# A change to a kernel

A Trainium2 kernel in raw Bass for eight cores. Each change is traced through the code before it is run; then its result is given, and at the end why.

## The inputs

From the reference program:

~~~python
D_MODEL = 1024
BATCH = 16
SEQ = 2048
DEPTH = 1
HEAD_DIM = 64
HEADS_PER_GROUP = 8
DILATED_GROUPS = ((128, 1), (512, 4), (2048, 16))
N_ATTN_HEADS = HEADS_PER_GROUP * len(DILATED_GROUPS)
ATTN_QKV_WIDTH = N_ATTN_HEADS * HEAD_DIM
ATTN_OUT_WIDTH = HEADS_PER_GROUP * HEAD_DIM
N_FOURIER_GROUPS = 4
FOURIER_GROUP_DIM = 128
FOURIER_WIDTH = N_FOURIER_GROUPS * FOURIER_GROUP_DIM
D_FF = 4 * D_MODEL
NUM_BUCKETS = 32
REL_MAX_DISTANCE = 1024
Q_OFF = 0
K_OFF = Q_OFF + ATTN_QKV_WIDTH
V_OFF = K_OFF + ATTN_QKV_WIDTH
F_OFF = V_OFF + ATTN_QKV_WIDTH
GA_OFF = F_OFF + FOURIER_WIDTH
GF_OFF = GA_OFF + D_MODEL
IN_WIDTH = GF_OFF + D_MODEL
DEEPNORM_ALPHA = (2 * DEPTH) ** 0.25
DEEPNORM_BETA = (8 * DEPTH) ** -0.25
LN_EPS = 1e-5
NEG_INF = -1e30
def setup_inputs(seed: int = 0) -> dict:
    key = jax.random.key(seed)
    ks = jax.random.split(key, 16)
    f32 = jnp.float32
    nrm = lambda k, shape, scale: jax.random.normal(k, shape, f32) * scale
    return {
        "x": nrm(ks[0], (BATCH, SEQ, D_MODEL), 1.0),
        "rel_bias": nrm(ks[1], (NUM_BUCKETS, N_ATTN_HEADS), 0.1),
        "w_in": nrm(ks[2], (DEPTH, D_MODEL, IN_WIDTH), D_MODEL ** -0.5),
        "w_fourier_out": nrm(ks[3], (DEPTH, FOURIER_WIDTH, D_MODEL), DEEPNORM_BETA * FOURIER_WIDTH ** -0.5),
        "w_attn_out": nrm(ks[4], (DEPTH, ATTN_OUT_WIDTH, D_MODEL), DEEPNORM_BETA * ATTN_OUT_WIDTH ** -0.5),
        "w_out": nrm(ks[5], (DEPTH, D_MODEL, D_MODEL), DEEPNORM_BETA * D_MODEL ** -0.5),
        "ln1_g": 1.0 + nrm(ks[6], (DEPTH, D_MODEL), 0.02),
        "ln1_b": nrm(ks[7], (DEPTH, D_MODEL), 0.02),
        "w_up": nrm(ks[8], (DEPTH, D_MODEL, D_FF), D_MODEL ** -0.5),
        "b_up": nrm(ks[9], (DEPTH, D_FF), 0.02),
        "w_down": nrm(ks[10], (DEPTH, D_FF, D_MODEL), DEEPNORM_BETA * D_FF ** -0.5),
        "b_down": nrm(ks[11], (DEPTH, D_MODEL), 0.02),
        "ln2_g": 1.0 + nrm(ks[12], (DEPTH, D_MODEL), 0.02),
        "ln2_b": nrm(ks[13], (DEPTH, D_MODEL), 0.02),
    }
~~~

## The kernel

This version passes the check below. Parts that the changes do not touch are left out, as marked.

~~~python
import numpy as np
import ml_dtypes
import concourse.bass as bass
import concourse.mybir as mybir
from concourse.bass_utils import run_bass_kernel_spmd
F32 = mybir.dt.float32
BF16 = mybir.dt.bfloat16
AF = mybir.ActivationFunctionType
ALU = mybir.AluOpType
NCORES = 8
S = 2048
D = 1024
# ... lines 13 to 29 left out
    __slots__ = ("eng", "fn", "deps", "dma", "sem", "val", "signal", "idx")
class KB:
# ... lines 32 to 42 left out
    def op(self, eng, fn, reads=(), writes=(), dma=False, is_out=False, after=()):
        o = Op()
        o.eng, o.fn, o.dma, o.signal, o.idx = eng, fn, dma, False, self.n
# ... lines 46 to 91 left out
    def emit(self):
# ... lines 93 to 126 left out
        with nc.Block() as block:
            @block.sync
            def _(eng):
                run("sp", eng)
            @block.scalar
            def _(eng):
                run("act", eng)
            @block.vector
            def _(eng):
                run("dve", eng)
            @block.gpsimd
            def _(eng):
                run("pool", eng)
            @block.tensor
            def _(eng):
                run("pe", eng)
class Mem:
# ... lines 144 to 146 left out
    def at(self, name, start, nbytes, nres=1):
# ... lines 148 to 167 left out
    def free(self, *names):
        for nm in names:
            hit = [reg for reg in self.regions if reg[4] == nm and reg[3]]
            assert len(hit) == 1, nm
            hit[0][3] = False
    def view(self, off, dtype, shape, parts=128, p0=0):
# ... lines 174 to 197 left out
def build(debug=None, nseq=NSEQ):
    nc = bass.Bass("TRN2", target_bir_lowering=False)
    kb = KB(nc)
    mem = Mem(nc)
# ... lines 202 to 215 left out
    dft_d = din("dft", [2, 2, 128, 8, 512], BF16)
    c1024_d = din("c1024", [1, S], BF16)
# ... lines 218 to 221 left out
    vecb_d = din("vecb", [128, 5, D])
# ... lines 223 to 228 left out
    bank_free = list(range(8))
    def next_bank():
        i = bank_free.pop(0)
        return banks[i], bres[i]
    def bfree(br):
        i = bres.index(br)
        assert i not in bank_free
        bank_free.append(i)
    cur = [0]
    def const(name, dtype, shape, nres=1):
# ... lines 239 to 247 left out
    alt, alt_r = const("alt", BF16, [2])
    wfc, wfc_r = const("wfc", BF16, [8, 516], nres=8)
# ... lines 250 to 254 left out
    def place(s, name, dtype, shape, off, parts=128, nres=1):
        n = 1
        for s_ in shape:
            n *= s_
        nb = n * (4 if dtype == F32 else 2)
        assert off + nb <= TOT, name
        a = BASE + (off if s % 2 == 0 else TOT - off - nb)
        return mem.view(a, dtype, shape, parts), mem.at(name, a, nb, nres)
    def dma(eng, out, in_, reads=(), writes=(), is_out=False, after=()):
        return kb.op(eng, lambda e: e.dma_start(out=out, in_=in_), reads, writes, dma=True, is_out=is_out, after=after)
# ... lines 265 to 271 left out
    def evac_copy(out, in_, reads, writes, scale=None, eng=None):
        if eng is None:
            eng = ("act", "dve")[evac_rr[0] % 2]
            evac_rr[0] += 1
        if eng == "act":
            if scale is None:
                return kb.op("act", lambda e: e.activation(out=out, in_=in_, func=AF.Copy), reads, writes)
            return kb.op("act", lambda e: e.activation(out=out, in_=in_, func=AF.Copy, scale=scale), reads, writes)
        if scale is None:
            return kb.op("dve", lambda e: e.tensor_copy(out=out, in_=in_), reads, writes)
        return kb.op("dve", lambda e: e.tensor_scalar(out=out, in0=in_, scalar1=scale, scalar2=None, op0=ALU.mult),
                     reads, writes)
    def mm(out, lhsT, rhs, start, stop, reads, writes, skip=False):
        if skip:
            return kb.op("pe", lambda e: e.matmul(out, lhsT, rhs, start=start, stop=stop, skip_group_check=True),
                         reads, writes)
        return kb.op("pe", lambda e: e.matmul(out, lhsT, rhs, start=start, stop=stop), reads, writes)
    class Ring:
        def __init__(self, n, nbuf, load):
            self.n, self.nbuf, self.load, self.nxt = n, nbuf, load, 0
        def need(self, k):
            lim = min(self.n - 1, k + self.nbuf - 1)
            while self.nxt <= lim:
                self.load(self.nxt, self.nxt % self.nbuf)
                self.nxt += 1
# ... lines 297 to 305 left out
    def emit_scratch_casts(n):
        for _ in range(n):
# ... lines 308 to 310 left out
    den_s = nc.dram_tensor("den_s", [1, 2 * S], F32).ap()
    rden_s = nc.dram_tensor("rden_s", [1, 2 * S], F32).ap()
    den_sr = [Res("den_s")]
    rden_sr = [Res("rden_s")]
    class _Stop(Exception):
        pass
# ... lines 317 to 323 stand in the diff
        q = Seq()
        q.xT, q.xT_r = place(s, "xT", BF16, [8, S], 0, nres=5)
        q.wv, q.wv_r = place(s, "wv", BF16, [2, 8, 512], 32768, nres=2)
        q.wqk, q.wqk_r = place(s, "wqk", BF16, [2, 2, 8, 128], 65536, nres=2)
        q.tab, q.tab_r = place(s, "tab", BF16, [3, 1024], 73728, nres=3)
# ... lines 329 to 335 stand in the diff
        q.wv_ring = Ring(3, 2, lambda k, b: dma("pool", q.wv[:, b], wv_d[k], after=q.gate, writes=[q.wv_r[b]]))
        q.tab_ring = Ring(12, 3, load_tab)
        q.jobs = [lambda: q.wv_ring.load(0, 0), lambda: load_x(0, 0, 256, [q.xT_r[0]]),
                  lambda: load_x(0, 256, 512, [q.xT_r[4]]), lambda: load_x(1, 0, 512, [q.xT_r[1]]),
                  lambda: q.wqk_ring.load(0, 0), lambda: load_x(2, 0, 512, [q.xT_r[2]]),
                  lambda: load_x(3, 0, 512, [q.xT_r[3]]), lambda: q.tab_ring.load(0, 0),
# ... lines 342 to 348 left out
    if True:
        def run_seq(s):
            q_ = nxt_q.pop(s)
            xT, xT_r = q_.xT, q_.xT_r
            wv, wv_r, wv_ring = q_.wv, q_.wv_r, q_.wv_ring
            wqk, wqk_r, wqk_ring = q_.wqk, q_.wqk_r, q_.wqk_ring
# ... lines 355 to 363 stand in the diff
            def wfc_steps():
                kb.op("dve", lambda e: e.memset(wfc[:, :, 260:516:64], 0.0), writes=wfc_r)
                for dc in range(8):
                    bk, br = next_bank()
                    for j in range(4):
                        mm(bk[:, j * 128:(j + 1) * 128], wft[:, j, dc * 128:(dc + 1) * 128],
                           ccsc[:, 0:128], j == 0, True, wft_r + ccsc_r, [br], skip=True)
                        if j == 3:
                            def ev(bk=bk, br=br, dc=dc):
                                v = bk[:, :].rearrange("p (j n) -> p j n", j=4)
                                evac_copy(wfc[:, dc, 0:256].rearrange("p (j n) -> p j n", j=4),
                                          v[:, :, 0:64], [br], [wfc_r[dc]], eng="act")
                                evac_copy(wfc[:, dc, 256:260].unsqueeze(2), v[:, :, 64:65], [br], [wfc_r[dc]],
                                          eng="act")
                                evac_copy(wfc[:, dc, 260:516].rearrange("p (j n) -> p j n", j=4)[:, :, 1:64],
                                          v[:, :, 65:128], [br], [wfc_r[dc]], eng="act")
                                bfree(br)
                            late.append(ev)
                        yield
            late = []
# ... lines 384 to 386 left out
            def v_chunk_steps(g, d, nkc, c, eng):
                seg, kc = c // nkc, c % nkc
                t0 = (128 * kc) * d + seg
                if len(bank_free) < 2:
                    run_late()
                bk, br = next_bank()
                for dc in range(8):
                    if d == 1:
                        lhsT = xT[:, dc, t0:t0 + 128]
                        xres = [xT_r[0 if t0 < 256 else 4]] if t0 < 512 else [xT_r[t0 // 512]]
                    elif d == 4:
                        lhsT = xT[:, dc, t0:t0 + 509:4]
                        xres = xr_of(kc)
                    else:
                        lhsT = xT[:, dc, seg:S:16]
                        xres = xT_r
# ... lines 403 to 410 stand in the diff
                        else:
                            late.append(ev)
                    yield
            qk, qk_r = place(s, "qk", BF16, [2, 2, S], 132864, nres=4)
            def proj_block(k, which, tq, eng):
                d = GROUPS[pairs[k][1]][1]
                wb = k % 2
                if len(bank_free) < 2:
                    run_late()
                bk, br = next_bank()
                for dc in range(8):
                    mm(bk[:, :], wqk[:, wb, which, dc, :], xT[:, dc, tq * 512:(tq + 1) * 512],
                       dc == 0, dc == 7, xr_of(tq) + [wqk_r[wb]], [br])
                    if dc == 7:
                        dst = qk[:, wb, which, :].rearrange("p (r l) -> p r l", r=d)[
                            :, :, tq * 512 // d:(tq + 1) * 512 // d]
                        src = bk[:, :].rearrange("p (m r) -> p r m", r=d)
                        def ev(dst=dst, src=src, bk=bk, br=br, which=which):
                            evac_copy(dst, src, [br], [qk_r[wb * 2 + which]],
                                      scale=(0.125 if which == 0 else None), eng=eng)
                            bfree(br)
                        if eng is None:
                            ev()
                        else:
                            late.append(ev)
                    yield
            def run_late():
# ... lines 438 to 444 stand in the diff
                        pass
                    run_late()
                for t2 in ((), (0, 1), (2,), (3,))[tq]:
                    for which in range(2):
                        for _ in proj_block(0, which, t2, None):
                            pass
            if s == 0:
# ... lines 452 to 458 stand in the diff
            acc0, acc0_r = place(s, "acc0", F32, [2, S], 149248, parts=65, nres=2)
# ... lines 460 to 472 stand in the diff
            def norm_dma(pp_):
                acc, acc_r = accs[pp_ % 2]
                dma("sp", den_s, acc[64:65, :, :].rearrange("o e t -> o (e t)"), reads=acc_r, writes=den_sr)
                dma("sp", rd, den_s.rearrange("o (p j) -> (o p) j", j=32), reads=den_sr, writes=rd_r)
            def norm_rec():
                kb.op("dve", lambda e: e.reciprocal(out=rd, in_=rd), rd_r, rd_r)
                dma("sp", rden_s.rearrange("o (p j) -> (o p) j", j=32), rd, reads=rd_r, writes=rden_sr)
                dma("sp", rbc.rearrange("p e t -> p (e t)"), rden_s.to_broadcast([64, 2 * S]), reads=rden_sr, writes=rbc_r)
# ... lines 481 to 493 stand in the diff
                wqk_ring.need(k)
                for which in range(2):
                    for tq in range(4):
                        for _ in proj_block(k, which, tq, eng):
                            yield
            def v_steps(g, eng=None):
                d = GROUPS[g][1]
                wv_ring.need(g)
                ones_col(g)
# ... lines 503 to 508 stand in the diff
                        yield
# ... lines 510 to 530 stand in the diff
                        kT = qk[b0:b0 + 64, wb, 1, :]
                        qkres = [qk_r[wb * 2], qk_r[wb * 2 + 1]]
                        visits = []
                        for c in range(16):
                            seg, kc = c // nkc, c % nkc
                            qa, qb = max(0, 128 * kc - 64), min(L, 128 * kc + 192)
# ... lines 537 to 541 left out
                            visits.append((c, seg * L + qa, qb - qa, j0, bank_i, bcol))
# ... lines 543 to 575 left out
                        for (c, q0, w, j0, bank_i, bcol) in visits:
                            pos = q0
                            while pos < q0 + w:
                                ot = pos // 512
                                end = min(q0 + w, (ot + 1) * 512)
                                pieces.append((bank_i, c, ot, pos, end, bcol + pos - q0))
                                total[ot] += 1
                                pos = end
                        queue = []
                        cur = [0, 0, None]
                        def emit_pv(bi, pb, pend):
                            for pc in pieces:
                                if pc[0] == bi:
                                    queue.append(pc + (pb,))
                            while cur[0] < 4:
                                ot = cur[0]
                                ready = [pc for pc in queue if pc[2] == ot]
                                if not ready:
                                    break
                                for pc in ready:
                                    queue.remove(pc)
                                    (b_, c, o_, pos, end, pcol, pb_) = pc
                                    if cur[2] is None:
                                        if not bank_free:
# ... lines 600 to 625 stand in the diff
                                pend.append(merge)
                                cur[0] += 1
                                cur[1], cur[2] = 0, None
                        return nb, emit_qk, emit_exp, emit_pv
                    heads = [make_head(0), make_head(1)]
                    items = [(hd, bi) for bi in range(heads[0][0]) for hd in heads]
                    def qk_pair(ii):
                        gens = [it[0][1](it[1]) for it in items[ii:ii + 2]]
# ... lines 634 to 636 left out
                                    gens.remove(gn)
                    qk_pair(0)
                    dense = dense_for(pair_i)
                    per = NDENSE[pair_i] // len(items)
# ... lines 641 to 648 stand in the diff
                        pb = pt_cnt[0] % 5
                        pt_cnt[0] += 1
                        it[0][2](it[1], pb)
                        for fn in late:
                            fn()
                        late.clear()
                        for mfn in pend:
                            mfn()
# ... lines 657 to 669 stand in the diff
                            next(dense, None)
                        if last is not None:
                            last[0][0][3](last[0][1], last[1], pend)
                        last = (it, pb)
                    for _ in dense:
                        pass
                    for fn in late:
                        fn()
                    late.clear()
                    last[0][0][3](last[0][1], last[1], pend)
                    for mfn in pend:
                        mfn()
                    if s == 0 and pair_i == 3:
# ... lines 683 to 770 stand in the diff
                    evac_copy(psb[:, sb_, :], pb[m][0][:, :], [pb[m][1]], [psb_r[sb_]], eng="act")
                    bfree(pb[m][1])
                for m in range(2):
                    sb_ = 2 * kt + m
# ... lines 775 to 802 stand in the diff
            wout, wout_r = place(s, "wout", BF16, [8, D], 151552)
            wup, wup_r = place(s, "wup", BF16, [2, 8, 512], 102400, nres=2)
            dma("sp", wout, wout_s, reads=wout_sr, writes=wout_r)
# ... lines 806 to 826 stand in the diff
            def ln_fin(sb):
                kb.op("dve", lambda e: e.bn_aggr(
                    out=st[:, sb, 12:14], in_=st[:, sb, 0:12].rearrange("p (a b) -> p a b", a=2)),
                    [st_r[sb]], [st_r[sb]])
                kb.op("dve", lambda e: e.tensor_scalar(
                    out=st[:, sb, 13:14], in0=st[:, sb, 13:14], scalar1=EPS, scalar2=None, op0=ALU.add),
# ... lines 833 to 836 left out
            def nbias(sb):
                kb.op("dve", lambda e: e.scalar_tensor_tensor(
                    out=st[:, sb, 15:16], in0=st[:, sb, 12:13], scalar=-1.0, in1=st[:, sb, 14:15],
                    op0=ALU.mult, op1=ALU.mult), [st_r[sb]], [st_r[sb]])
# ... lines 841 to 892 left out
            def ln2_norm(tq, sub, w):
# ... lines 894 to 907 left out
                kb.op("pool", lambda e: e.tensor_tensor(
                    out=R[:, w:1024], in0=R[:, w:1024], in1=vecb[:, VG2, w:1024], op=ALU.mult),
                    [Rr[0], vecb_r[VG2]], Rr)
                kb.op("pool", lambda e: e.tensor_tensor(
                    out=R[:, w:1024], in0=R[:, w:1024], in1=vecb[:, VB2, w:1024], op=ALU.add),
                    [Rr[0], vecb_r[VB2]], Rr)
                stores.append((lambda dst, srcap, rs: lambda: dma("sp", dst, srcap, reads=rs, is_out=True))(
                    out_d[s, tok, :], R[:, :], Rr))
            for dc in range(8):
                wg_ring.need(dc)
                emit_scratch_casts(1)
# ... lines 919 to 928 stand in the diff
                        bk, br = next_bank()
                        for kc in range(8):
                            mm(bk[:, :], wgt[:, af, kc, :], xT[:, kc, cs], kc == 0, kc == 7,
                               xr_of(tq) + [wgt_r[af]], [br])
                        kb.op("act", (lambda bk, gbuf, af: lambda e: e.activation(
# ... lines 934 to 951 stand in the diff
                    bfree(brf)
                    kb.op("dve", (lambda gbuf, dc, cs: lambda e: e.tensor_tensor(
                        out=mergedT[:, dc, cs], in0=t12[:, 0, :], in1=t12[:, 1, :], op=ALU.add))(gbuf, dc, cs),
                        [t12_r[0], t12_r[1]], [mergedT_r[dc if dc < 7 else 7 + tq]])
# ... lines 956 to 959 left out
            if debug is not None and debug[0] == "mergedT" and s == 0:
                finish_debug(mergedT, mergedT_r)
            mem.free("xT", "attnT", "reft", "wao", "wfo", "wgB", "gts", "t12")
# ... lines 963 to 970 stand in the diff
            wdx = []
            VC, VG2, VB2 = range(3)
            def load_vecb():
                for q in range(3):
                    dma("sp", vecb[:, q], vecb_d[:, 2 + q, :], writes=[vecb_r[q]])
                kb.op("dve", lambda e: e.scalar_tensor_tensor(
                    out=vecb[:, VC], in0=vb1, scalar=ALPHA, in1=vecb[:, VC], op0=ALU.mult, op1=ALU.add),
                    vb1_r + [vecb_r[VC]], [vecb_r[VC]])
            def up_fg(tq, fg):
                k = tq * 8 + fg
                wup_ring.need(k)
# ... lines 982 to 1118 left out
def host_inputs(x, rel_bias, w_in, w_fourier_out, w_attn_out, w_out, ln1_g, ln1_b, w_up, b_up, w_down, b_down,
# ... lines 1120 to 1122 left out
    Q, K_, V_, F_, GA, GF = 0, 1536, 3072, 4608, 5120, 6144
    def tile_w(w):
        return np.ascontiguousarray(w.reshape(8, 128, -1).transpose(1, 0, 2))
    wqk = np.stack([np.stack([tile_w(w_in[:, Q + 128 * p:Q + 128 * (p + 1)]),
# ... lines 1127 to 1131 left out
    wfr = np.asarray(w_fourier_out, f32)[0].reshape(4, 128, D)
# ... lines 1133 to 1140 left out
    wdn = np.ascontiguousarray(wd.reshape(4, 8, 128, 2, 512).transpose(3, 0, 2, 1, 4)).reshape(8, 128, 8, 512)
    rb = np.asarray(rel_bias, f32)
    i = np.arange(128)[:, None]
    j = np.arange(256)[None, :]
    rel = i - j + 64
# ... lines 1146 to 1152 stand in the diff
            t_ = np.where(valid, rb[bk, 8 * g + 2 * pp_ + e2], f32(NEG))
            if d == 16:
                tab[k, :, 128 * e2:128 * e2 + 128] = t_[:, 64:192]
            else:
                tab[k, :, 512 * e2:512 * e2 + 512] = np.tile(t_, (1, 2))
    n = np.arange(S, dtype=np.int64)
    ang = 2.0 * np.pi * ((n[:, None] * n[None, :]) % S).astype(np.float64) / S
    cs = np.stack([np.cos(ang), np.sin(ang)]) / np.sqrt(S)
    c1024 = np.ascontiguousarray(cs[0, S // 2:S // 2 + 1, :]).astype(ml_dtypes.bfloat16)
    dft = cs[:, :S // 2, :S // 2].reshape(2, 8, 128, 2, 512).transpose(3, 0, 2, 1, 4)
    alt = np.repeat(cs[0, :128, S // 2:S // 2 + 1], 2, axis=1).astype(ml_dtypes.bfloat16)
    dft = np.ascontiguousarray(dft).astype(ml_dtypes.bfloat16)
# ... lines 1165 to 1169 left out
    def pp(v):
# ... lines 1171 to 1199 left out
~~~

## The check

Each version is built for the chip and then run in the instruction-level simulator with its race detector on. The run must end, and the outputs must be finite and agree with the reference within bounds. A version can fail by a data race, a semaphore race, a deadlock, NaN or inf, wrong values, a read of memory that it has not written, or a refusal by the build. The simulator fills memory that was never written with NaN and refuses most reads of bytes that still belong to an earlier tile.

## Change 1, to the kernel above

~~~diff
--- before.py
+++ after.py
@@ -317,7 +317,8 @@
     def finish_debug(ap, rs):
         dma("sp", dbg_d, ap, reads=rs, is_out=True)
         raise _Stop()
-    pair_order = [4 * g + pp for pp in range(4) for g in range(3)]
+    pairs = [(pp, g) for pp in range(4) for g in ((0, 1, 2) if pp < 3 else (2, 1, 0))]
+    pair_order = [4 * g + pp for pp, g in pairs]
     class Seq:
         pass
     def prefetch(s):
@@ -329,7 +330,7 @@
         def load_x(tq, h0, h1, res):
             dma("pool", q.xT[:, :, tq * 512 + h0:tq * 512 + h1], xt_d[s, tq][:, :, h0:h1], after=q.gate, writes=res)
         def load_tab(k, b):
-            n = 256 if k % 3 == 2 else 1024
+            n = 256 if pairs[k][1] == 2 else 1024
             dma("pool", q.tab[:, b, 0:n], tab_d[k][:, 0:n], after=q.gate, writes=[q.tab_r[b]])
         q.wqk_ring = Ring(12, 2, lambda k, b: dma("pool", q.wqk[:, b], wqk_d[pair_order[k]].rearrange(
             "a p c n -> p a c n"), after=q.gate, writes=[q.wqk_r[b]]))
@@ -355,9 +356,9 @@
             tab, tab_r, tab_ring = q_.tab, q_.tab_r, q_.tab_ring
             def xr_of(tq):
                 return [xT_r[0], xT_r[4]] if tq == 0 else [xT_r[tq]]
-            V, V_r = place(s, "V", BF16, [3, 16, 8, 65], 82944, nres=3)
-            def ones_col(g, V=V, V_r=V_r):
-                kb.op("dve", lambda e: e.memset(V[:, g, :, :, 64:65], 1.0), writes=[V_r[g]])
+            Vs = [place(s, "V%d" % g, BF16, [16, 8, 65], 82944 + 16640 * g) for g in range(3)]
+            def ones_col(g):
+                kb.op("dve", lambda e: e.memset(Vs[g][0][:, :, :, 64:65], 1.0), writes=Vs[g][1])
             ones_col(0)
             if s == 0:
                 wft, wft_r = place(s, "wft", BF16, [4, D], 49152)
@@ -403,8 +404,8 @@
                     mm(bk[:, :], lhsT, wv[:, g % 2, dc, :], dc == 0, dc == 7, xres + [wv_r[g % 2]], [br])
                     if dc == 7:
                         def ev(bk=bk, br=br):
-                            evac_copy(V[:, g, c, :, 0:64], bk[:, :].rearrange("p (h e) -> p h e", h=8), [br],
-                                      [V_r[g]], eng=eng)
+                            evac_copy(Vs[g][0][:, c, :, 0:64], bk[:, :].rearrange("p (h e) -> p h e", h=8), [br],
+                                      Vs[g][1], eng=eng)
                             bfree(br)
                         if eng is None:
                             ev()
@@ -438,7 +439,6 @@
                 for fn in late:
                     fn()
                 late.clear()
-            pairs = [(pp, g) for pp in range(4) for g in range(3)]
             for tq in range(4):
                 for c in range(4 * tq, 4 * tq + 4):
                     for _ in v_chunk_steps(0, 1, 16, c, "act" if (s > 0 and tq < 3) else None):
@@ -452,7 +452,7 @@
                 dma("pool", wft, wft_d, writes=wft_r)
             tab_ring.need(0)
             def tab_exp(k):
-                n = 256 if k % 3 == 2 else 1024
+                n = 256 if pairs[k][1] == 2 else 1024
                 kb.op("act", lambda e: e.activation(out=tab[:, k % 3, 0:n], in_=tab[:, k % 3, 0:n], func=AF.Exp),
                       [tab_r[k % 3]], [tab_r[k % 3]])
             tab_exp(0)
@@ -460,13 +460,13 @@
             acc1_r = []
             acc1 = None
             PTa, PTa_r = place(s, "PT", BF16, [3, 512], 79872, nres=3)
-            PTb, PTb_r = place(s, "PT2", BF16, [2, 512], 198528, nres=2)
+            PTb, PTb_r = place(s, "PT2", BF16, [2, 512], 198656, nres=2)
             PTs = [PTa[:, 0], PTa[:, 1], PTa[:, 2], PTb[:, 0], PTb[:, 1]]
             PT_r = PTa_r + PTb_r
             rbc, rbc_r = place(s, "rbc", F32, [2, S], 165632, parts=64)
             rd, rd_r = place(s, "rd", F32, [32], 182016)
             if s > 0:
-                attn_t = place(s, "attnT", BF16, [4, S], 49152, nres=4)
+                attn_t = place(s, "attnT", BF16, [4, S], 49152, nres=7)
             else:
                 attn_t = None
             accs = [(acc0, acc0_r), None]
@@ -481,13 +481,12 @@
             def norm_mul(pp_, part=None):
                 acc, acc_r = accs[pp_ % 2]
                 attnT, attnT_r = attn_t
-                for e2 in range(2):
-                    for tq in ((0, 1), (2, 3))[part % 2] if part is not None and part // 2 == e2 else (
-                            range(4) if part is None else ()):
+                for tq in range(4) if part is None else (part,):
+                    for e2 in range(2):
                         cs = slice(tq * 512, (tq + 1) * 512)
                         kb.op("dve", (lambda cs, e2: lambda e: e.tensor_tensor(
                             out=attnT[64 * e2:64 * e2 + 64, pp_, cs], in0=acc[0:64, e2, cs], in1=rbc[:, e2, cs],
-                            op=ALU.mult))(cs, e2), [acc_r[e2]] + rbc_r, [attnT_r[pp_]])
+                            op=ALU.mult))(cs, e2), [acc_r[e2]] + rbc_r, [attnT_r[pp_ if pp_ < 3 else 3 + tq]])
             pt_cnt = [0]
             pending_norm = None
             def proj_steps(k, eng=None):
@@ -503,6 +502,46 @@
                 for c in range(16):
                     for _ in v_chunk_steps(g, d, S // d // 128, c, eng):
                         yield
+            H = S // 2
+            def fold(c):
+                b = c % 2
+                lo = 1 if c == 0 else 0
+                x0 = xT[:, :, 128 * c + lo:128 * c + 128]
+                x1 = xT[:, :, S - 128 * c - lo:S - 128 * c - 128:-1]
+                for eo, op in ((0, ALU.add), (1, ALU.subtract)):
+                    kb.op("dve", (lambda b, lo, x0, x1, eo, op: lambda e: e.tensor_tensor(
+                        out=xeo[:, b, eo, :, lo:128], in0=x0, in1=x1, op=op))(b, lo, x0, x1, eo, op),
+                        xT_r, [xeo_r[b]])
+                if c == 0:
+                    kb.op("dve", lambda e: e.tensor_copy(out=xeo[:, 0, 0, :, 0:1], in_=xT[:, :, 0:1]), xT_r, [xeo_r[0]])
+                    kb.op("dve", lambda e: e.memset(xeo[:, 0, 1, :, 0:1], 0.0), (), [xeo_r[0]])
+            def ab_steps():
+                for c in range(8):
+                    for eo, n0, n1 in ((0, 0, 260), (1, 260, 516)):
+                        if len(bank_free) < 2:
+                            run_late()
+                        bk, br = next_bank()
+                        for dc in range(8):
+                            mm(bk[:, 0:n1 - n0], xeo[:, c % 2, eo, dc, :], wfc[:, dc, n0:n1], dc == 0, dc == 7,
+                               [xeo_r[c % 2], wfc_r[dc]], [br])
+                            if dc == 7:
+                                def ev(bk=bk, br=br, c=c, eo=eo, n0=n0, n1=n1):
+                                    evac_copy(AB[:, c, n0:n1], bk[:, 0:n1 - n0], [br], [AB_r[2 * c + eo]], eng="act")
+                                    bfree(br)
+                                    if eo == 1 and c + 2 < 8:
+                                        fold(c + 2)
+                                late.append(ev)
+                            yield
+                bk, br = next_bank()
+                a1024, a1024_r = fx["a1024"]
+                for dc in range(8):
+                    mm(bk[0:1, 0:260], xT[:, dc, H:H + 1], wfc[:, dc, 0:260], dc == 0, dc == 7, xT_r + [wfc_r[dc]], [br])
+                    if dc == 7:
+                        def ev2(bk=bk, br=br):
+                            evac_copy(a1024, bk[0:1, 0:260], [br], a1024_r, eng="act")
+                            bfree(br)
+                        late.append(ev2)
+                    yield
             def dense_for(k):
                 if k < 2:
                     for _ in v_steps(k + 1, "act"):
@@ -510,21 +549,25 @@
                 if k + 1 < len(pairs):
                     for _ in proj_steps(k + 1, "act"):
                         yield
+                if k == 11:
+                    for _ in ab_steps():
+                        yield
                 if s == 0 and k in (2, 3):
                     for _ in range(16):
                         next(wfc_gen, None)
                         yield
             wfc_gen = wfc_steps() if s == 0 else iter(())
-            dftb, dftb_r = place(s, "dftb", BF16, [2, 8, 512], 182144, nres=2)
-            dft_ring = Ring(4, 2, lambda k, b: dma("sp", dftb[:, b], dft_d[k // 2, k % 2], writes=[dftb_r[b]]))
-            NDENSE = [192, 192] + [80 if s == 0 else 64] * 2 + [64] * 7 + [0]
+            fx = {}
+            NDENSE = [192, 192] + [80 if s == 0 else 64] * 2 + [64] * 7 + [144]
+            AB, AB_r = place(s, "AB", BF16, [8, 516], 182144, nres=16)
+            xeo, xeo_r = place(s, "xeo", BF16, [2, 2, 8, 128], 190400, nres=2)
             for pair_i, (pp, g) in enumerate(pairs):
                 if True:
                     win, d = GROUPS[g]
                     L = S // d
                     nkc = L // 128
                     wb = pair_i % 2
-                    def make_head(e2, g=g, d=d, L=L, nkc=nkc, pp=pp, wb=wb, ts=pair_i % 3):
+                    def make_head(e2, g=g, d=d, L=L, nkc=nkc, pp=pp, wb=wb, ts=pair_i % 3, fresh=pair_i % 3 == 0):
                         hg = 2 * pp + e2
                         b0 = 64 * e2
                         qT = qk[b0:b0 + 64, wb, 0, :]
@@ -600,26 +643,26 @@
                                             run_late()
                                         cur[2] = next_bank()
                                     ob, obr = cur[2]
-                                    mm(ob[0:65, pos - ot * 512:end - ot * 512], V[:, g, c, hg, :],
+                                    mm(ob[0:65, pos - ot * 512:end - ot * 512], Vs[g][0][:, c, hg, :],
                                        PTs[pb_][:, pcol:pcol + end - pos],
-                                       cur[1] == 0, False, [V_r[g], PT_r[pb_]], [obr], skip=True)
+                                       cur[1] == 0, False, Vs[g][1] + [PT_r[pb_]], [obr], skip=True)
                                     cur[1] += 1
                                 if cur[1] < total[ot]:
                                     break
                                 ob, obr = cur[2]
                                 def merge(ot=ot, ob=ob, obr=obr):
                                     acc, acc_r = accs[pp % 2]
+                                    src = ob[0:65, :]
                                     if g == 0:
                                         av = acc[:, e2, ot * 512:(ot + 1) * 512]
-                                        kb.op("dve", lambda e: e.tensor_copy(out=av, in_=ob[0:65, :]),
-                                              [obr], [acc_r[e2]])
                                     elif g == 1:
                                         av = acc[:, e2, ot:S:4]
-                                        kb.op("dve", lambda e: e.tensor_tensor(out=av, in0=ob[0:65, :], in1=av, op=ALU.add),
-                                              [obr, acc_r[e2]], [acc_r[e2]])
                                     else:
                                         av = acc[:, e2, :].rearrange("p (n r) -> p r n", r=16)[:, 4 * ot:4 * ot + 4, :]
-                                        src = ob[0:65, :].rearrange("p (j n) -> p j n", j=4)
+                                        src = src.rearrange("p (j n) -> p j n", j=4)
+                                    if fresh:
+                                        kb.op("dve", lambda e: e.tensor_copy(out=av, in_=src), [obr], [acc_r[e2]])
+                                    else:
                                         kb.op("dve", lambda e: e.tensor_tensor(out=av, in0=src, in1=av, op=ALU.add),
                                               [obr, acc_r[e2]], [acc_r[e2]])
                                     bfree(obr)
@@ -641,8 +684,20 @@
                     if pair_i >= 1:
                         emit_scratch_casts(1)
                     tab_ring.need(pair_i)
+                    if pair_i == 10:
+                        mem.free("V2")
+                        fx["dft0"] = place(s, "dft0", BF16, [2, 8, 512], 116224, nres=2)
                     if pair_i == 11:
-                        dft_ring.need(0)
+                        mem.free("V1", "acc0")
+                        fx["dft1"] = place(s, "dft1", BF16, [2, 8, 512], 99584, nres=2)
+                        c1024, c1024_r = place(s, "c1024", BF16, [S], 149248, parts=1)
+                        a1024, a1024_r = place(s, "a1024", BF16, [260], 153344, parts=1)
+                        fx["a1024"] = (a1024, a1024_r)
+                        dma("sp", c1024, c1024_d, writes=c1024_r)
+                    if pair_i >= 10:
+                        tb, tb_r = fx["dft%d" % (pair_i - 10)]
+                        for k in range(2):
+                            dma("sp", tb[:, k], dft_d[pair_i - 10, k], writes=[tb_r[k]])
                     pend = []
                     last = None
                     for ii, it in enumerate(items):
@@ -657,13 +712,14 @@
                         pend = []
                         if ii == 4 and pair_i + 1 < len(pairs):
                             tab_exp(pair_i + 1)
-                        if pending_norm is not None and g == 1:
-                            if ii == 1:
-                                norm_rec()
-                            if 9 <= ii < 13:
-                                norm_mul(pending_norm, ii - 9)
-                            if ii == 12:
+                        if pending_norm is not None and pair_i % 3 == 0 and ii == len(items) - 2:
+                            norm_rec()
+                        if pending_norm is not None and pair_i % 3 == 1 and ii >= len(items) - 4:
+                            norm_mul(pending_norm, ii - len(items) + 4)
+                            if ii == len(items) - 1:
                                 pending_norm = None
+                        if pair_i == 10 and ii in (8, 10):
+                            fold((ii - 8) // 2)
                         if ii % 2 == 0 and ii + 2 < len(items):
                             qk_pair(ii + 2)
                         for _ in range(per):
@@ -683,88 +739,64 @@
                         for _ in wfc_gen:
                             pass
                         mem.free("wft")
-                        attn_t = place(s, "attnT", BF16, [4, S], 49152, nres=4)
+                        attn_t = place(s, "attnT", BF16, [4, S], 49152, nres=7)
                     if pair_i == 2:
                         mem.free("wv")
                         accs[1] = place(s, "acc1", F32, [2, S], 32768, parts=65, nres=2)
-                if g == 2:
+                if pair_i % 3 == 2:
                     norm_dma(pp)
                     pending_norm = pp
-            mem.free("wqk", "tab", "PT", "PT2", "V", "qk", "acc0")
+            mem.free("wqk", "tab", "PT", "PT2", "V0", "qk")
             attnT, attnT_r = attn_t
             wao, wao_r = place(s, "wao", BF16, [4, D], 65536)
             wfo, wfo_r = place(s, "wfo", BF16, [4, D], 73728)
             dma("pool", wao, wao_d, writes=wao_r)
             dma("pool", wfo, wfo_d, writes=wfo_r)
-            H = S // 2
-            xeo, xeo_r = place(s, "xeo", BF16, [3, 2, 8, 128], 149248, nres=3)
-            AB, AB_r = place(s, "AB", BF16, [8, 516], 102400, nres=16)
-            c1024, c1024_r = place(s, "c1024", BF16, [S], 110656, parts=1)
-            a1024, a1024_r = place(s, "a1024", BF16, [260], 114752, parts=1)
             psb, psb_r = place(s, "psb", F32, [4, 512], 132864, nres=4)
-            nyq, nyq_r = place(s, "nyq", BF16, [S], 141056, parts=4)
-            dma("sp", c1024, c1024_d, writes=c1024_r)
-            def fold(c):
-                b = c % 3
-                lo = 1 if c == 0 else 0
-                x0 = xT[:, :, 128 * c + lo:128 * c + 128]
-                x1 = xT[:, :, S - 128 * c - lo:S - 128 * c - 128:-1]
-                for eo, op in ((0, ALU.add), (1, ALU.subtract)):
-                    kb.op("dve", (lambda b, lo, x0, x1, eo, op: lambda e: e.tensor_tensor(
-                        out=xeo[:, b, eo, :, lo:128], in0=x0, in1=x1, op=op))(b, lo, x0, x1, eo, op),
-                        xT_r, [xeo_r[b]])
-                if c == 0:
-                    kb.op("dve", lambda e: e.tensor_copy(out=xeo[:, 0, 0, :, 0:1], in_=xT[:, :, 0:1]), xT_r, [xeo_r[0]])
-                    kb.op("dve", lambda e: e.memset(xeo[:, 0, 1, :, 0:1], 0.0), (), [xeo_r[0]])
-            fold(0)
-            fold(1)
-            bk, br = next_bank()
-            for dc in range(8):
-                mm(bk[0:1, 0:260], xT[:, dc, H:H + 1], wfc[:, dc, 0:260], dc == 0, dc == 7, xT_r + [wfc_r[dc]], [br])
-            evac_copy(a1024, bk[0:1, 0:260], [br], a1024_r, eng="act")
-            bfree(br)
-            for c in range(8):
-                if c + 2 < 8:
-                    fold(c + 2)
-                for eo, n0, n1 in ((0, 0, 260), (1, 260, 516)):
-                    bk, br = next_bank()
-                    for dc in range(8):
-                        mm(bk[:, 0:n1 - n0], xeo[:, c % 3, eo, dc, :], wfc[:, dc, n0:n1], dc == 0, dc == 7,
-                           [xeo_r[c % 3], wfc_r[dc]], [br])
-                    evac_copy(AB[:, c, n0:n1], bk[:, 0:n1 - n0], [br], [AB_r[2 * c + eo]], eng="act")
-                    bfree(br)
-            norm_rec()
+            nyq, nyq_r = place(s, "nyq", BF16, [S], 141056, parts=4, nres=2)
+            reft, reft_r = place(s, "reft", BF16, [4, S], 81920, nres=8)
             AEr = AB_r[0::2]
             AOr = AB_r[1::2]
             msl = ((0, 128), (128, 256), (256, 260))
             for kt in range(2):
                 k0 = kt * 512
                 pb = [next_bank() for _ in range(3)]
-                dft_ring.need(2 * kt)
+                dftb, dftb_r = fx["dft%d" % kt]
                 for c in range(8):
                     for m in range(3):
                         a, z = msl[m]
                         mm(pb[m][0][0:z - a, :], AB[:, c, a:z], dftb[:, 0, c, :], c == 0, False,
-                           AEr + [dftb_r[0]], [pb[m][1]])
+                           [AEr[c], dftb_r[0]], [pb[m][1]])
                 for m in range(3):
                     a, z = msl[m]
                     mm(pb[m][0][0:z - a, :], a1024[0:1, a:z], c1024[0:1, k0:k0 + 512], False, True,
                        a1024_r + c1024_r, [pb[m][1]])
                 if kt == 0:
-                    norm_mul(pending_norm)
-                    mem.free("acc1", "rbc", "rd")
-                    reft, reft_r = place(s, "reft", BF16, [4, S], 32768, nres=4)
+                    bkh, brh = next_bank()
+                    for c in range(9):
+                        for m in range(3):
+                            a, z = msl[m]
+                            if c < 8:
+                                mm(bkh[0:z - a, m:m + 1], AB[:, c, a:z], alt[:, 0:1], c == 0 and m == 0, False,
+                                   [AEr[c]] + alt_r, [brh], skip=True)
+                            else:
+                                mm(bkh[0:z - a, m:m + 1], a1024[0:1, a:z], c1024[0:1, H:H + 1], False, True,
+                                   a1024_r + c1024_r, [brh], skip=True)
+                    evac_copy(nyq[:, H:H + 1], bkh[0:4, 2:3], [brh], [nyq_r[1]], eng="act")
+                    for ch in range(4):
+                        evac_copy(reft[:, ch, H:H + 1], bkh[:, ch % 2:ch % 2 + 1], [brh], [reft_r[2 * ch + 1]], eng="act")
+                    bfree(brh)
+                    norm_rec()
                 qb = [next_bank() for _ in range(2)]
-                dft_ring.need(2 * kt + 1)
                 for c in range(8):
                     for m in range(2):
                         mm(qb[m][0][:, :], AB[:, c, 260 + 128 * m:388 + 128 * m], dftb[:, 1, c, :], c == 0, c == 7,
-                           AOr + [dftb_r[1]], [qb[m][1]])
+                           [AOr[c], dftb_r[1]], [qb[m][1]])
                 bk, br = pb[2]
                 lo = 1 if kt == 0 else 0
                 mir = slice(S - k0 - lo, S - k0 - 512, -1)
-                evac_copy(nyq[:, k0:k0 + 512], bk[0:4, :], [br], nyq_r, eng="act")
-                evac_copy(nyq[:, mir], bk[0:4, lo:512], [br], nyq_r, eng="act")
+                evac_copy(nyq[:, k0:k0 + 512], bk[0:4, :], [br], [nyq_r[kt]], eng="act")
+                evac_copy(nyq[:, mir], bk[0:4, lo:512], [br], [nyq_r[kt]], eng="act")
                 bfree(br)
                 for m in range(2):
                     sb_ = 2 * kt + m
@@ -775,28 +807,19 @@
                     for (ch, sgn, sgm) in ((m, ALU.add, ALU.subtract), (2 + m, ALU.subtract, ALU.add)):
                         kb.op("dve", (lambda ch, sgn, sb_, m, k0, qb: lambda e: e.tensor_tensor(
                             out=reft[:, ch, k0:k0 + 512], in0=psb[:, sb_, :], in1=qb[m][0][:, :], op=sgn))(
-                            ch, sgn, sb_, m, k0, qb), [psb_r[sb_], qb[m][1]], [reft_r[ch]])
+                            ch, sgn, sb_, m, k0, qb), [psb_r[sb_], qb[m][1]], [reft_r[2 * ch + kt]])
                         kb.op("dve", (lambda ch, sgm, sb_, m, mir, lo, qb: lambda e: e.tensor_tensor(
                             out=reft[:, ch, mir], in0=psb[:, sb_, lo:512], in1=qb[m][0][:, lo:512], op=sgm))(
-                            ch, sgm, sb_, m, mir, lo, qb), [psb_r[sb_], qb[m][1]], [reft_r[ch]])
+                            ch, sgm, sb_, m, mir, lo, qb), [psb_r[sb_], qb[m][1]], [reft_r[2 * ch + kt]])
                     bfree(qb[m][1])
-            bk, br = next_bank()
-            for c in range(9):
-                for m in range(3):
-                    a, z = msl[m]
-                    if c < 8:
-                        mm(bk[0:z - a, m:m + 1], AB[:, c, a:z], alt[:, 0:1], c == 0 and m == 0, False,
-                           AEr + alt_r, [br], skip=True)
-                    else:
-                        mm(bk[0:z - a, m:m + 1], a1024[0:1, a:z], c1024[0:1, H:H + 1], False, True,
-                           a1024_r + c1024_r, [br], skip=True)
-            evac_copy(nyq[:, H:H + 1], bk[0:4, 2:3], [br], nyq_r, eng="act")
-            for ch in range(4):
-                evac_copy(reft[:, ch, H:H + 1], bk[:, ch % 2:ch % 2 + 1], [br], [reft_r[ch]], eng="act")
-            bfree(br)
-            for m in range(2):
-                dma("sp", reft[0:128:64, 2 + m, :], nyq[2 * m:2 * m + 2, :], reads=nyq_r, writes=[reft_r[2 + m]])
-            mem.free("xeo", "AB", "c1024", "a1024", "psb", "nyq", "dftb")
+                for m in range(2):
+                    for cs in ((slice(0, 512), slice(S - 510, S)) if kt == 0 else (slice(512, S - 510),)):
+                        dma("sp", reft[0:128:64, 2 + m, cs], nyq[2 * m:2 * m + 2, cs], reads=nyq_r if kt else [nyq_r[0]],
+                            writes=[reft_r[4 + 2 * m + kt]])
+                if kt == 0:
+                    norm_mul(pending_norm)
+                    mem.free("acc1", "rbc", "rd")
+            mem.free("xeo", "AB", "c1024", "a1024", "psb", "nyq", "dft0", "dft1")
             if debug is not None and debug[0] == "reft" and s == 0:
                 finish_debug(reft, reft_r)
             mergedT, mergedT_r = place(s, "mergedT", BF16, [8, S], 167936, nres=11)
@@ -806,21 +829,24 @@
             wup_ring = Ring(32, 2, lambda k, b: dma("sp", wup[:, b], wup_s[k % 8], reads=[wup_sr[k % 8]],
                                                     writes=[wup_r[b]]))
             wup_ring.need(0)
-            wgs = [place(s, "wgA", BF16, [2, 8, 128], 81920, nres=2), place(s, "wgB", BF16, [2, 8, 128], 86016, nres=2)]
-            gts, gts_r = place(s, "gts", BF16, [2, 2, 512], 90112, nres=4)
-            t12, t12_r = place(s, "t12", F32, [2, 512], 94208, nres=2)
+            wgs = [place(s, "wgA", BF16, [2, 8, 128], 145152, nres=2), place(s, "wgB", BF16, [2, 8, 128], 36864, nres=2)]
+            gts, gts_r = place(s, "gts", BF16, [2, 2, 512], 40960, nres=4)
+            t12, t12_r = place(s, "t12", F32, [2, 512], 45056, nres=2)
             vb1, vb1_r = place(s, "vb1", F32, [D], 98304)
             wg_ring = Ring(8, 2, lambda k, b: dma(
                 "pool", wgs[b][0], wg_d.rearrange("(a c) p k n -> c p a k n", a=2)[k], writes=wgs[b][1]))
             xr, xr_r = place(s, "xr", F32, [2, D], 126976, nres=2)
             hb, hb_r = place(s, "hb", BF16, [4, D], 118784, nres=4)
-            Rs = [place(s, "R0", F32, [4, D], 135168, nres=4)]
+            Rs = []
+            vg1, vg1_r = place(s, "vg1", F32, [D], 32768)
             def Rt(tq, sub):
                 a_, r_ = Rs[tq % 2]
                 return a_[:, sub, :], [r_[sub]]
             xr_ring = Ring(16, 2, lambda k, b: dma("sp", xr[:, b, :], x_d[s, k * 128:(k + 1) * 128, :],
                                                    writes=[xr_r[b]]))
             stores = []
+            xr_ring.need(0)
+            dma("sp", vg1, vecb_d[:, 0, :], writes=vg1_r)
             dma("sp", vb1, vecb_d[:, 1, :], writes=vb1_r)
             def ln_half(src, sb, half, rs):
                 kb.op("dve", lambda e: e.bn_stats(out=st[:, sb, half * 6:half * 6 + 6], in_=src), rs, [st_r[sb]])
@@ -919,10 +945,8 @@
                 wgt, wgt_r = wgs[dc % 2]
                 if dc == 7:
                     mem.free("wgA")
-                    vg1, vg1_r = place(s, "vg1", F32, [D], 81920)
-                    xr_ring.need(0)
-                    dma("sp", vg1, vecb_d[:, 0, :], writes=vg1_r)
-                for tq in range(4):
+                    Rs.append(place(s, "R0", F32, [4, D], 135168, nres=4))
+                def gates(tq):
                     cs = slice(tq * 512, (tq + 1) * 512)
                     gbuf = (dc * 4 + tq) % 2
                     for af in range(2):
@@ -934,18 +958,27 @@
                             out=gts[:, gbuf, af, :], in_=bk[:, :], func=AF.Sigmoid))(bk, gbuf, af),
                             [br], [gts_r[gbuf * 2 + af]])
                         bfree(br)
+                for tq in range(4):
+                    cs = slice(tq * 512, (tq + 1) * 512)
+                    gbuf = (dc * 4 + tq) % 2
+                    if dc > 0 or tq not in (1, 2):
+                        gates(tq)
+                    if dc == 0 and tq == 0:
+                        gates(1)
                     bka, bra = next_bank()
                     for hp in range(4):
                         mm(bka[:, :], wao[:, hp, dc * 128:(dc + 1) * 128], attnT[:, hp, cs], hp == 0, hp == 3,
-                           attnT_r + wao_r, [bra])
+                           attnT_r[0:3] + [attnT_r[3 + tq]] + wao_r, [bra])
                     kb.op("dve", (lambda bka, gbuf: lambda e: e.tensor_tensor(
                         out=t12[:, 0, :], in0=bka[:, :], in1=gts[:, gbuf, 0, :], op=ALU.mult))(bka, gbuf),
                         [bra, gts_r[gbuf * 2]], [t12_r[0]])
                     bfree(bra)
+                    if dc == 0 and tq == 1:
+                        gates(2)
                     bkf, brf = next_bank()
                     for gq in range(4):
                         mm(bkf[:, :], wfo[:, gq, dc * 128:(dc + 1) * 128], reft[:, gq, cs], gq == 0, gq == 3,
-                           reft_r + wfo_r, [brf])
+                           reft_r[0::2] * (tq in (0, 3)) + reft_r[1::2] * (tq > 0) + wfo_r, [brf])
                     kb.op("dve", (lambda bkf, gbuf: lambda e: e.tensor_tensor(
                         out=t12[:, 1, :], in0=bkf[:, :], in1=gts[:, gbuf, 1, :], op=ALU.mult))(bkf, gbuf),
                         [brf, gts_r[gbuf * 2 + 1]], [t12_r[1]])
@@ -963,8 +996,8 @@
             Rs.append(place(s, "R1", F32, [4, D], 16384, nres=4))
             h1T, h1T_r = place(s, "h1T", BF16, [8, 512], 90112)
             rr, rr_r = place(s, "rr", F32, [2, 512], 86016, nres=2)
-            wdn, wdn_r = place(s, "wdn", BF16, [2, 8, 512], 65536, nres=2)
-            hidT, hidT_r = place(s, "hidT", BF16, [32, 512], 32768, nres=32)
+            wdn, wdn_r = place(s, "wdn", BF16, [2, 8, 512], 69632, nres=2)
+            hidT, hidT_r = place(s, "hidT", BF16, [32, 512], 36864, nres=32)
             vecb, vecb_r = place(s, "vecb", F32, [3, D], 4096, nres=3)
             wdn_ring = Ring(32 if s + 1 < nseq else 28, 2, lambda k, b: dma(
                 "sp", wdn[:, b], wdn_s[k % 8], reads=[wdn_sr[k % 8]], writes=[wdn_r[b]]))
@@ -1146,7 +1179,8 @@
     valid = np.abs(rel) <= 64
     tab = np.zeros((12, 128, 1024), f32)
     for k in range(12):
-        pp_, g = k // 3, k % 3
+        pp_ = k // 3
+        g = k % 3 if pp_ < 3 else 2 - k % 3
         d = GROUPS[g][1]
         bk = t5_buckets(rel * d)
         for e2 in range(2):
~~~

### Trace

1. The diff, hunk by hunk.
- `pairs`: for pp = 3 the order is g = 2, 1, 0; `pair_order`, `load_tab`, `tab_exp` and the host `tab` follow it.
- `V` splits into V0, V1, V2 at 82944, 99584, 116224, one resource each.
- `PT2` moves to 198656; `attnT` gets 7 resources; `norm_mul` parts go by tq.
- `fold` moves into pairs 10 and 11 and `ab_steps` becomes dense work of pair 11; `AB` at 182144, `xeo` (2 buffers) at 190400; `NDENSE[11]` = 144.
- `merge` copies when `fresh`, adds otherwise.
- Pair 10 places `dft0` over V2; pair 11 places `dft1` over V1, `c1024` and `a1024` over acc0.
- New timing of `norm_rec`, `norm_mul`.
- `reft` at 81920 with 8 resources, `nyq` with 2; the column-H block moves into kt = 0; the `nyq` to `reft` DMAs are cut by columns inside the kt loop.
- `wgA`, `wgB`, `gts`, `t12`, `vg1`, `R0`, `wdn`, `hidT` move; `gates(tq)` is reordered; the output matmuls read narrower resource lists.

2. Pair order. k = 9, 10, 11 are (3,2), (3,1), (3,0). The host gives `2 - k % 3` = 2, 1, 0, and `pair_order` gives 11, 7, 3, all equal to 4g + pp. `fresh` holds at k = 0, 3, 6, 9. At k = 9 the g = 2 view `[:, 4*ot:4*ot+4, :]` with r = 16 covers all 16 residues over ot = 0..3, so the copy fills all of acc before pairs 10 and 11 add. V2 is last read in pair 9 and V1 in pair 10, matching the frees.

3. Layout in attention. Each V is 16·8·65·2 = 16640 bytes; V2 ends at 132864 = `qk`. `dft0` is 16384 bytes, 116224 to 132608; `dft1` 99584 to 115968. `AB` is 8256 bytes, ending at 190400; `xeo` is 8192, ending at 198592; `PT2` ends at 200704 against 200576 before. `TOT` is left out, so the assert in `place` cannot be tested. `c1024` spans 149248 to 153344 and `a1024` follows with 520 bytes.

4. May acc0 be freed at pair 11? pp = 2 uses acc0, with `norm_dma(2)` after pair 8. `norm_rec` runs in pair 9 at `ii == len(items) - 2`, `norm_mul` parts 0..3 in the last four items of pair 10. All its reads are issued before `mem.free("V1", "acc0")`. pp = 3 uses acc1, whose last reader for pp = 1 sits in pair 7, before the fresh copy in pair 9. `rbc` for pp = 3 is written by `norm_rec()` in kt = 0 ahead of `norm_mul(pending_norm)`.

5. `fold` with two buffers. fold(0) and fold(1) run in pair 10 at ii = 8, 10; the item count comes from left-out lines. fold(c+2) runs in the `ev` of (c, eo = 1), after both matmul groups that read buffer c % 2 are issued. Is it issued before the matmuls of c + 2? That `ev` is queued at dense step 16c + 16, and c + 2 begins at step 16c + 33. `late` is flushed at every item, so any `per` of 16 or less closes it; the old schedule used ii up to 12 for g = 1, so 13 or more items give `per` of at most 11, if pair 11 has a similar count. Steps total 128 + 8 = 136 against 144; `next(dense, None)` tolerates the surplus.

6. Layout after attention. `reft` spans 81920 to 98304, over freed PT and V0. `psb` 132864 to 141056 and `nyq` to 145152 lie in freed `qk`. `wgA` spans 145152 to 149248; `R0` (135168 to 151552) is placed after `mem.free("wgA")`. `vg1`, `wgB`, `gts`, `t12` fill 32768 to 49152, the freed acc1. `hidT` 36864 to 69632 clears `vg1`; `wdn` ends at 86016 = `rr`. No overlap among the printed places.

7. What kt = 0 writes in `nyq`. k0 = 0, lo = 1. `nyq[:, k0:k0 + 512]` is columns 0..511. `mir = slice(S - k0 - lo, S - k0 - 512, -1)` = slice(2047, 1536, -1): columns 2047 down to 1537, 511 elements, matching `bk[0:4, 1:512]`. For kt = 1: columns 512..1023, and slice(1536, 1024, -1), columns 1536 down to 1025. Column 1024 comes from `bkh` under `nyq_r[1]`. The same columns apply to `reft`, under `reft_r[2 * ch + kt]`.

8. What the new DMAs move. kt = 0: `slice(0, 512)` and `slice(S - 510, S)` = columns 1538..2047, 510 elements. kt = 1: `slice(512, S - 510)` = columns 512..1537. Coverage is complete, and each source column is written before its read: kt = 1 reads `nyq_r` whole, so column 1537 under `nyq_r[0]` is ordered. But the split is at 1538, while the compute split of step 7 is at 1537.

9. Is `reft` column 1537 ordered? In kt = 0 the DVE writes `reft[:, ch, mir]` for ch = 2 + m on all 128 partitions, column 1537 included, declaring `reft_r[2 * ch + 0]` = `reft_r[4]` or `reft_r[6]`. In kt = 1 the DMA writes `reft[0:128:64, 2 + m, 512:1538]`, partitions 0 and 64, column 1537 included, declaring `reft_r[4 + 2 * m + 1]` = `reft_r[5]` or `reft_r[7]`. The declared resources differ, so no direct edge joins these two writes. An indirect chain exists: the DMA depends on the kt = 1 DVE writes under `reft_r[5]`/`[7]`, which come later on the same queue. The Trainium skill, "PSUM — Partial Sum Buffer", states that the VectorE queue is strict FIFO. "VectorE: DVE Perf Modes" warns that this is no data fence between consecutive ops, but that one intervening op removes the stale read. Several DVE ops lie between, among them the eight of `norm_mul`. On the engine the DVE write lands first and the DMA value stays.

10. Readers of column 1537. It lies in tq = 3 (1536..2047), which reads `reft_r[0::2] + reft_r[1::2]`, so both writers are waited for. tq = 0 (0..511) needs only the even resources. tq = 1, 2 (512..1535) hold kt = 1 columns and column 1024, all under odd resources. The kt = 0 DMA on 1538..2047 follows the DVE writes through `reft_r[4 + 2m]`. Step 8's offset therefore moves one column to the later DMA and loses none.

11. Column-H block. `bkh` is a fourth bank beside `pb`, then `qb` takes two; at most 6 of 8 are held. Only the first matmul carries start, and the groups use columns 0, 1, 2, the idiom that the PSUM page allows for one bank. `reft[:, ch, H]` under `reft_r[2 * ch + 1]` precedes the kt = 1 DMA under the same resource.

12. `gates` at dc = 0. Order: gates(0) into gbuf 0, gates(1) into gbuf 1, the tq = 0 products, then at tq = 1 gates(2) into gbuf 0, whose two readers were issued in tq = 0. tq = 2 reads gbuf 0; gates(3) writes gbuf 1 after both tq = 1 readers. `attnT_r[3 + tq]` matches the writer index in `norm_mul` for pp = 3.

13. Weighing. No certain fault appears in the printed lines. The riskiest access is the kt = 1 DMA write of `reft` column 1537 against the kt = 0 DVE write, closed through `writes=[reft_r[4 + 2 * m + kt]]` and DVE queue order; a race report there is possible. The 128-byte growth against the unseen `TOT` is second. The forecast is a pass.

Verdict before the run: it passes the check (chance of passing: 66 in 100).

### Result

The version passed the check.

## Why change 1 passed

A near version failed with a data race:

~~~text
RaceCondition: Single-core race (core 0)
WRITE(pool) without proper synchronization with prior op WRITE(pool) that updates d_10 to 32, but this WRITE only waited on d_10 >= 16. The prior op is SDMA packets on HWDGE queue of SP (qSPDynamicHW) engines 0,1 (#26 on engine 0).
The two writes touch different bytes of one aligned 4-byte SBUF block, which the hardware read-modify-writes as a unit.
Prior Instruction I-271 :  SP DMACopy out=[dt.bfloat16@pool_set+51537:[[6807552, 2], [1, 511]]] in=[dt.bfloat16@pool_set+77009:[[106368, 2], [1, 511]]] queue=qSPDynamicHW mode=Copy oob_is_err=True cce_op=AluOpType.bypass single_packet=False ant_dge_precooked=False  update:S[d_10]+=16
[cut]
~~~

From that version to this one:

~~~diff
--- before.py
+++ after.py
@@ -814,6 +814,6 @@
                     bfree(qb[m][1])
                 for m in range(2):
-                    for cs in ((slice(0, 512), slice(S - 511, S)) if kt == 0 else (slice(512, S - 511),)):
-                        dma("sp", reft[0:128:64, 2 + m, cs], nyq[2 * m:2 * m + 2, cs], reads=[nyq_r[kt]],
+                    for cs in ((slice(0, 512), slice(S - 510, S)) if kt == 0 else (slice(512, S - 510),)):
+                        dma("sp", reft[0:128:64, 2 + m, cs], nyq[2 * m:2 * m + 2, cs], reads=nyq_r if kt else [nyq_r[0]],
                             writes=[reft_r[4 + 2 * m + kt]])
                 if kt == 0:
@@ -962,5 +962,5 @@
                     cs = slice(tq * 512, (tq + 1) * 512)
                     gbuf = (dc * 4 + tq) % 2
-                    if dc > 0 or tq != 1:
+                    if dc > 0 or tq not in (1, 2):
                         gates(tq)
                     if dc == 0 and tq == 0:
@@ -974,4 +974,6 @@
                         [bra, gts_r[gbuf * 2]], [t12_r[0]])
                     bfree(bra)
+                    if dc == 0 and tq == 1:
+                        gates(2)
                     bkf, brf = next_bank()
                     for gq in range(4):
~~~

The weak spot is the column cut of the `nyq` to `reft` DMAs. `reft` is bf16, so columns 1536 and 1537 share one 4-byte word. The message gives the rule for this pair: the unordered writes to different bytes of one aligned 4-byte SBUF block race. In the Trainium skill, "SBUF — State Buffer" reports exact bytes for bf16 DMAs into SBUF at a 2-byte offset; harm on the chip is not run.

In the near version the kt = 0 DMA took `slice(S - 511, S)`, columns 1537..2047. That is I-271: 511 elements, odd start 51537. It declares `reft_r[4 + 2 * m]`, while column 1536 is written in kt = 1 under `reft_r[5 + 2 * m]`. The later write is cut from the message; it is likely the kt = 1 DVE write of `reft[:, ch, mir]`.

`slice(S - 510, S)` starts at 1538, a word boundary, so the kt = 0 DMA leaves that word alone. The kt = 1 DMA `slice(512, S - 510)` writes both halves after the DVE writes. It now reads `nyq` column 1537, written under `nyq_r[0]`, which `reads=nyq_r if kt else [nyq_r[0]]` orders. The original kernel wrote whole rows in one DMA per channel.

The trace in hindsight. Steps 8 to 10 decided it: they found the cut at 1538 against 1537 and the widened `reads`, but tested same-column writes only and missed the shared 4-byte word that explains the cut.

Step 3 is false in "the assert in `place` cannot be tested": `mergedT` at 167936 with 32768 bytes already ends at 200704 in the passing kernel, the same end as `PT2`. Step 11's "at most 6 of 8" overcounts; `bfree(brh)` precedes `qb`, so the peak is 5.

Step 5 rested on item counts from left-out lines. The pass settles those, the space doubt and, for the simulator, step 9's chain on column 1537.

To carry over. When a bf16 SBUF tile is split by columns between a DMA write and an engine write that declare different resources, check that each cut falls on an even element, since the race detector treats an aligned 4-byte block as one unit for such a pair. After moving a cut, check that the DMA's `reads` cover the writer of the moved column.
